# A change to a kernel

A Trainium2 kernel in Tile for eight cores. Each change is traced through the code before it is run; then its result is given, and at the end why.

## The inputs

From the reference program:

~~~python
D_MODEL = 2048
BATCH = 1
SEQ = 512
DEPTH = 1
N_MIXERS = 3
D_INNER = D_MODEL
DIFF_HEADS = 8
DIFF_QK_DIM = D_INNER // (2 * DIFF_HEADS)
DIFF_V_DIM = 2 * DIFF_QK_DIM
MOBA_HEADS = 16
MOBA_HEAD_DIM = D_INNER // MOBA_HEADS
MOBA_BLOCK = 256
MOBA_TOPK = 3
MOBA_Q_CHUNK = 32
FOX_HEADS = 16
FOX_HEAD_DIM = D_INNER // FOX_HEADS
FORGET_W_SCALE = 0.1
FORGET_B_MIN = 2.0
FORGET_B_MAX = 5.0
REL_BUCKETS = 32
REL_MAX_DIST = 128
REL_HEADS = 16
Q_BLOCK = 128
LN_EPS = 1e-5
RMS_EPS = 1e-5
NEG = -1e30
DN_ALPHA = (2.0 * DEPTH) ** 0.25
DN_BETA = (8.0 * DEPTH) ** -0.25
kernel_name = "hybrid_diff_moba_fox_deepnorm"
~~~

The reference program's inputs, by name, type and shape, before any split over the cores:

~~~text
x: bfloat16 [1, 512, 2048]
rel_bias: bfloat16 [32, 16]
w_in_0: bfloat16 [2048, 8192]
lam_q1_0: bfloat16 [128]
lam_k1_0: bfloat16 [128]
lam_q2_0: bfloat16 [128]
lam_k2_0: bfloat16 [128]
subln_g_0: bfloat16 [256]
w_out_0: bfloat16 [2048, 2048]
ln_g_0: bfloat16 [2048]
ln_b_0: bfloat16 [2048]
w_in_1: bfloat16 [2048, 8192]
w_out_1: bfloat16 [2048, 2048]
ln_g_1: bfloat16 [2048]
ln_b_1: bfloat16 [2048]
w_in_2: bfloat16 [2048, 8208]
b_f_2: bfloat16 [16]
w_out_2: bfloat16 [2048, 2048]
ln_g_2: bfloat16 [2048]
ln_b_2: bfloat16 [2048]
w_in_3: bfloat16 [2048, 8192]
lam_q1_3: bfloat16 [128]
lam_k1_3: bfloat16 [128]
lam_q2_3: bfloat16 [128]
lam_k2_3: bfloat16 [128]
subln_g_3: bfloat16 [256]
w_out_3: bfloat16 [2048, 2048]
ln_g_3: bfloat16 [2048]
ln_b_3: bfloat16 [2048]
~~~

## The kernel

This version passes the check below.

~~~python
import math
import ml_dtypes
import numpy as np
import concourse.bass as bass
from concourse import mybir
from concourse.libnrt import PhysicalAddress, get_dma_mask_from_physical, logical_to_physical_core_id
from concourse.masks import make_identity
ACT = mybir.ActivationFunctionType
ALU = mybir.AluOpType
BF = mybir.dt.bfloat16
U16 = mybir.dt.uint16
F32 = mybir.dt.float32
PSUM = bass.MemoryType.PSUM
GROUPS = [list(range(8))]
ALPHA = 2.0 ** 0.25
LAM_INIT = 0.8 - 0.6 * math.exp(0.0)
EPS = 1e-5
NEG = -1e30
def input_shard_spec():
    a = ("core_a", "core_b", "hbm")
    spec = {"rel_bias": (None, a)}
    for i in (1, 2, 3):
        spec[f"w_in_{i}"] = (a, None)
        spec[f"w_out_{i}"] = (a, None)
    return spec
def _bucket_onehot():
    m = np.arange(640)
    n = 511 - m
    nf = np.maximum(n, 1).astype(np.float32)
    large = 16 + (np.log(nf / np.float32(16)) / np.float32(math.log(128 / 16)) * np.float32(16)).astype(np.int32)
    bucket = np.where(n < 16, np.maximum(n, 0), np.minimum(large, 31))
    hot = np.zeros((33, 640), np.float32)
    hot[bucket, m] = 1.0
    hot[:32, n < 0] = 0.0
    hot[32, n < 0] = NEG
    return hot.astype(ml_dtypes.bfloat16)
class Schedule:
    def __init__(self):
        self.ops = []
    def add(self, name, eng, dur, deps, fn, prio):
        self.ops.append([name, eng, dur, deps, fn, prio, None])
        return self.ops[-1]
    def emit(self):
        free, todo = {}, list(self.ops)
        placed = []
        while todo:
            best = None
            for o in todo:
                if any(d[6] is None for d, _ in o[3]):
                    continue
                ready = max([d[6] + lat for d, lat in o[3]], default=0.0)
                start = max(ready, free.get(o[1], 0.0))
                key = (round(start, 4), o[5])
                if best is None or key < best[0]:
                    best = (key, start, o)
            _, start, o = best
            o[6] = start + o[2]
            free[o[1]] = o[6]
            todo.remove(o)
            placed.append((start, len(placed), o))
        for _, _, o in sorted(placed, key=lambda p: p[:2]):
            if o[4] is not None:
                o[4]()
        return placed
def kernel(tc, ins, outs):
    nc = tc.nc
    x, w_in, w_out, out = ins["x"], ins["w_in_0"], ins["w_out_0"], outs[0]
    ET = mybir.EngineType
    with (
        tc.tile_pool(name="sb", bufs=1) as sb,
        tc.tile_pool(name="wk", bufs=2) as wk,
        tc.tile_pool(name="ps", bufs=1, space=PSUM) as ps,
        tc.tile_pool(name="dr", bufs=1, space=bass.MemoryType.DRAM) as dr,
        tc.manual_schedule(engines={ET.PE, ET.Activation, ET.DVE, ET.Pool, ET.SP}),
    ):
        every = [sb.tile([128, 8, 256], BF, name=f"every{i}") for i in range(4)]
        rows = [sb.tile([128, 8, 256], BF, name=f"rows{i}") for i in range(4)]
        stats = [sb.tile([128, 8, 6], F32, name=f"stats{i}") for i in range(4)]
        xTr = [sb.tile([128, 8, 256], BF, name=f"xTr{j}") for j in range(3)]
        shared = [t[:] for t in every + rows + stats + xTr]
        with tc.collective(replica_groups=GROUPS, shared_outs=shared, sems=20) as cc:
            def gather(dst, src, sem):
                inc = cc.remote_dma_broadcast_einops(
                    dst[:], src, remote_sem=cc.sems[sem], repeat="R p f -> S p R f", local_sem=cc.sems[15]
                )
                arrivals.append(cc.wait_inc(cc.sems[sem], inc, acquire=[dst[:]]))
                sent.append(src)
            def to_first(dst, src, sem, last):
                sent.append(src)
                for arm in tc.SwitchCoreId([ET.Pool], n=256):
                    rank = arm.logical % 8
                    chip = arm.logical - rank
                    cores = [logical_to_physical_core_id(chip + r, arm.node_id_4) for r in range(8)]
                    masks = [get_dma_mask_from_physical(c, cores[0]) for c in cores]
                    to = PhysicalAddress.from_phys(cores[0], node_id=arm.node_id_4)
                    assert cores[rank] == int(arm) % 128 and to.rid == arm.pa.rid
                    if rank > 0:
                        cc.remote_dma(
                            dst[:, rank, :], src, remote_sem=cc.sems[sem if rank < 4 else sem + 8], pid=to.pnc, routing_id=to.rid,
                            dma_engine_mask=masks[rank], local_sem=cc.sems[15],
                        )
                    if last:
                        mine = 4 * masks[rank].bit_count() if rank > 0 else 0
                        done = 11 * nc.gpsimd.remote_dma_broadcast_local_sem_inc + mine
                        cc.wait_inc(cc.sems[15], done, acquire_for_writing=sent, block_collective=True)
                    if rank == 0:
                        cc.wait_inc(cc.sems[sem], sum(m.bit_count() for m in masks[1:4]), acquire=[dst[:, 0:4]])
                        cc.wait_inc(cc.sems[sem + 8], sum(m.bit_count() for m in masks[4:]), acquire=[dst[:, 4:8]])
            def after(later, earlier, reason):
                info = mybir.DependencyInfo(mybir.DependencyClass.Sync, mybir.DependencyReason.DATA)
                tc.add_manual_dep(later.ins, earlier.ins.name, info, reason=reason)
            def store(i, p0, p1, c0, c1, behind):
                if i == 3 and c0 == 4:
                    nop = nc.sync.nop()
                    for a in arrivals:
                        after(nop, a, "see the arrivals before the last store")
                for arm in tc.SwitchCoreId([ET.SP], n=256):
                    if arm.logical % 8 == 0:
                        dma = nc.sync.dma_start(
                            out=out[0, i * 128 + p0 : i * 128 + p1, c0 * 256 : c1 * 256],
                            in_=rows[i][p0:p1, c0:c1].rearrange("p a b -> p (a b)")
                        )
                        if behind is not None:
                            after(dma, behind, "keep this core's sends ahead of its stores")
            sent, arrivals = [], []
            _body(tc, nc, ins, x, w_in, w_out, out, sb, wk, ps, dr, every, rows, stats, xTr, gather, to_first, store)
def _body(tc, nc, ins, x, w_in, w_out, out, sb, wk, ps, dr, every, rows, stats, xTr, gather, to_first, store):
    xv = x[0].rearrange("(b p) d -> p b d", p=128)
    NL = 4
    korder = [0, 1, 2, 3] + [NL + 3 * m + j for j in range(3) for m in range(4)]
    ident = sb.tile([128, 128], BF, name="ident")
    make_identity(nc, ident[:])
    warm = sb.tile([128, 512], BF, name="warm")
    nc.vector.memset(warm[:], 0.0)
    nhalf = sb.tile([128, 1], F32, name="nhalf")
    nc.vector.memset(nhalf[:], -0.5)
    epst = sb.tile([128, 1], F32, name="epst")
    nc.vector.memset(epst[:], EPS)
    ones = sb.tile([128, 128], F32, name="ones")
    nc.vector.memset(ones[:], 1.0)
    tabl = sb.tile([33, 2], BF, name="tabl")
    nc.vector.memset(tabl[:], 1.0)
    xn = [sb.tile([128, 4, 256], BF, name=f"xn{c}") for c in range(NL // 2)]
    xo = sb.tile([128, 2, 384], BF, name="xo")
    wqk = [sb.tile([128, 2, 256], BF, name=f"wqk{kt}") for kt in range(16)]
    wv = [sb.tile([128, 2, 256], BF, name=f"wv{c}") for c in range(8)]
    wz = [sb.tile([128, 2, 256], BF, name=f"wz{c}") for c in range(8)]
    wo = sb.tile([128, 16, 256], BF, name="wo")
    lamv = sb.tile([128, 4], BF, name="lamv")
    subg = sb.tile([128, 2], BF, name="subg")
    xres = sb.tile([128, 4, 256], BF, name="xres")
    lng = sb.tile([128, 256], BF, name="lng")
    lnb = sb.tile([128, 256], BF, name="lnb")
    def load_wqk(kt):
        src = w_in[kt * 128 : (kt + 1) * 128, 0:4096].rearrange("p (c n) -> p c n", c=2)
        nc.sync.dma_start(out=wqk[kt][:], in_=src[:, :, bass.ds(col, 256)])
    def load_w2(dst, c, base):
        src = w_in[c * 256 : (c + 1) * 256, base : base + 2048].rearrange("(a p) n -> p a n", p=128)
        nc.sync.dma_start(out=dst[c][:], in_=src[:, :, bass.ds(col, 256)])
    def load_x(c, eng):
        eng.dma_start(out=xn[c][:], in_=xv[:, :, c * 256 : (c + 1) * 256])
    load_x(0, nc.scalar)
    hot_d = nc.inline_tensor(_bucket_onehot(), name="bucket_onehot")
    hot = sb.tile([33, 640], BF, name="hot")
    nc.scalar.dma_start(out=hot[:], in_=hot_d[:])
    nc.scalar.dma_start(out=tabl[0:32], in_=ins["rel_bias"][:, :])
    pid = nc.sync.partition_id()
    col = nc.sync.snap(pid * 256)
    half = nc.sync.snap(pid % 2)
    rowx = nc.sync.snap(half * 256)
    colx = nc.sync.snap((pid // 2) * 384 + NL * 128)
    nc.sync.dma_start(
        out=xo[:], in_=x[0][bass.ds(rowx, 256), bass.ds(colx, 384)].rearrange("(b p) d -> p b d", p=128)
    )
    load_wqk(0)
    load_wqk(1)
    load_x(1, nc.sync)
    for kt in korder[2:]:
        load_wqk(kt)
    for c in range(8):
        load_w2(wv, c, 4096)
    for c in range(8):
        load_w2(wz, c, 6144)
    wov = w_out[:, :].rearrange("(k p) n -> p k n", p=128)
    for c in range(4):
        nc.sync.dma_start(out=wo[:, 4 * c : 4 * c + 4, :], in_=wov[:, 4 * c : 4 * c + 4, bass.ds(col, 256)])
    nc.sync.dma_start(out=xres[:], in_=xv[:, :, bass.ds(col, 256)])
    nc.sync.dma_start(out=lng[:], in_=ins["ln_g_0"][bass.ds(col, 256)].partition_broadcast(128))
    nc.sync.dma_start(out=lnb[:], in_=ins["ln_b_0"][bass.ds(col, 256)].partition_broadcast(128))
    xTl = sb.tile([128, NL, 512], BF, name="xTl")
    acc = [ps.tile([128, 512], F32, name=f"acc{m}", tag=f"acc{m}") for m in range(4)]
    def xT(kt):
        if kt < NL:
            return xTl[:, kt, :]
        m, j = divmod(kt - NL, 3)
        return xTr[j][:, 2 * m : 2 * m + 2, :].rearrange("p h s -> p (h s)")
    def xTb(kt, i):
        if kt < NL:
            return xTl[:, kt, i * 128 : (i + 1) * 128]
        m, j = divmod(kt - NL, 3)
        return xTr[j][:, 2 * m + i // 2, (i % 2) * 128 : (i % 2) * 128 + 128]
    def big():
        return ps.tile([128, 512], F32, name="big", tag="big", bufs=2)
    def small(shape, dt):
        return ps.tile(shape, dt, name="small", tag="small", bufs=2)
    def transpose_x(dst, blocks, eng):
        pt = ps.tile([128, 512], BF, name="pxt", tag=("big", "small")[eng], bufs=2)
        for b, src in enumerate(blocks):
            nc.tensor.transpose(pt[:, b * 128 : (b + 1) * 128], src, ident[:])
        n = 128 * len(blocks)
        (nc.vector.tensor_copy if eng == 0 else nc.scalar.copy)(out=dst, in_=pt[:, 0:n])
    def qk_proj(kt):
        for m in range(4):
            nc.tensor.matmul(
                acc[m][:], wqk[kt][:, m // 2, (m % 2) * 128 : (m % 2) * 128 + 128], xT(kt),
                start=(kt == 0), stop=(kt == korder[15]),
            )
    def local_x(kt):
        lo = (kt % 2) * 128
        transpose_x(xTl[:, kt, :], [xn[kt // 2][:, b, lo : lo + 128] for b in range(4)], kt % 2)
    pw = small([128, 512], F32)
    for _ in range(5):
        nc.tensor.matmul(pw[:], warm[:, 0:128], warm[:], start=True, stop=True)
    local_x(0)
    local_x(1)
    for j in range(3):
        xTo = sb.tile([128, 256], BF, name=f"xTo{j}")
        transpose_x(xTo[:], [xo[:, b, j * 128 : (j + 1) * 128] for b in range(2)], j % 2)
        gather(xTr[j], xTo[:], 12 + j)
        if j == 0:
            qk_proj(0)
    for k, nm in enumerate(("lam_q1_0", "lam_k1_0", "lam_q2_0", "lam_k2_0")):
        nc.gpsimd.dma_start(out=lamv[:, k : k + 1], in_=ins[nm][:].rearrange("(p o) -> p o", o=1))
    nc.gpsimd.dma_start(out=subg[:], in_=ins["subln_g_0"][:].rearrange("(j p) -> p j", p=128))
    for kt in range(2, NL):
        local_x(kt)
        qk_proj(kt - 1)
    qk_proj(NL - 1)
    for kt in korder[NL : NL + 3]:
        qk_proj(kt)
    pa, pb = big(), small([128, 128], F32)
    nc.tensor.matmul(pa[0:2, :], tabl[:], hot[:, 0:512], start=True, stop=True)
    nc.tensor.matmul(pb[0:2, :], tabl[:], hot[:, 512:640], start=True, stop=True)
    bvec = sb.tile([2, 640], BF, name="bvec")
    nc.vector.tensor_copy(out=bvec[:, 0:512], in_=pa[0:2, :])
    nc.vector.tensor_copy(out=bvec[:, 512:640], in_=pb[0:2, :])
    scr = dr.tile([128 * 1280], BF, name="scr")
    copies = scr[:].rearrange("(o p h m) -> o p h m", o=1, p=128, h=2)
    bias = sb.tile([128, 2, 512], BF, name="bias")
    skew = scr[127 : 127 + 128 * 1279].rearrange("(p k) -> p k", p=128)
    for h in range(2):
        nc.gpsimd.dma_start(
            out=copies[:, :, h, :], in_=bvec[h : h + 1, :].unsqueeze(1).to_broadcast([1, 128, 640])
        )
    for h in range(2):
        nc.gpsimd.dma_start(out=bias[:, h, :], in_=skew[:, h * 640 : h * 640 + 512])
    for kt in korder[NL + 3 : 12]:
        qk_proj(kt)
    lamp = sb.tile([128, 2], F32, name="lamp")
    lamv2 = lamv[:].rearrange("p (a b) -> p a b", b=2)
    nc.vector.tensor_tensor(lamp[:].unsqueeze(2), lamv2[:, :, 0:1], lamv2[:, :, 1:2], ALU.mult)
    coef = sb.tile([128, 2], F32, name="coef")
    nc.vector.tensor_scalar(coef[:], subg[:], (1.0 - LAM_INIT) * 0.5 * 16.0, None, ALU.mult)
    plam = small([128, 2], F32)
    nc.tensor.matmul(plam[:], ones[:], lamp[:], start=True, stop=True)
    elam = sb.tile([128, 2], F32, name="elam")
    nc.scalar.activation(elam[:], plam[:], ACT.Exp)
    nlam = sb.tile([128, 1], F32, name="nlam")
    nc.vector.tensor_scalar(nlam[:], elam[:, 1:2], elam[:, 0:1], LAM_INIT, ALU.subtract, ALU.subtract)
    for kt in korder[12:]:
        qk_proj(kt)
    qT = sb.tile([128, 2, 512], BF, name="qT")
    kT = sb.tile([128, 2, 512], BF, name="kT")
    for h in range(2):
        nc.scalar.mul(out=qT[:, h, :], in_=acc[h][:], mul=128.0 ** -0.5)
        nc.vector.tensor_copy(out=kT[:, h, :], in_=acc[2 + h][:])
    sch = Schedule()
    pe, act, dve, pool, sp, dma = "PE", "ACT", "DVE", "POOL", "SP", "DMA"
    mm = 1.0 / 1950.0
    V = sb.tile([128, 4, 256], BF, name="V")
    psw = [ps.tile([128, 1024], BF, name=f"psw{b}", tag="small", bufs=2) for b in range(2)]
    pbig = [ps.tile([128, 512], F32, name=f"pbig{b}", tag="big", bufs=2) for b in range(2)]
    def t(shape, dt, name):
        return sb.tile(shape, dt, name=name)
    evac = sch.add("evac", act, 1.0, [], None, 0)
    sch_ops = {}
    def add(name, eng, dur, deps, fn, prio=5.0):
        sch_ops[name] = sch.add(name, eng, dur, [(sch_ops[d] if isinstance(d, str) else d, lat) for d, lat in deps], fn, prio)
    X = 0.15
    vseq = []
    order = "v0 v1 z0 v2 z1 v3 z2 z3".split()
    slot = {}
    for n, o in enumerate(order):
        slot[o] = n % 2
    def attention(i):
        W = (i + 1) * 128
        ssum = t([128, 2], F32, f"ssum{i}")
        L = [t([128, 512], F32, f"L{i}{h}") for h in range(2)]
        P = [t([128, 512], F32, f"P{i}{h}") for h in range(2)]
        mx = [t([128, 1], F32, f"mx{i}{h}") for h in range(2)]
        for h in (1, 0):
            S = acc[h]
            def f_s(h=h, S=S):
                nc.tensor.matmul(S[:, 0:W], qT[:, h, i * 128 : (i + 1) * 128], kT[:, h, 0:W], start=True, stop=True)
            def f_t(h=h, S=S):
                nc.vector.tensor_tensor_reduce(
                    L[h][:, 0:W], S[:, 0:W], bias[:, h, (3 - i) * 128 : 512], -1.0, 3e38, ALU.add, ALU.min, mx[h][:]
                )
            def f_e(h=h):
                nc.scalar.activation(
                    P[h][:, 0:W], L[h][:, 0:W], ACT.Exp, bias=mx[h][:], scale=-1.0, accum_out=ssum[:, h : h + 1]
                )
            prev = [(f"ttr{i-1}{h}", X)] if i else []
            add(f"S{i}{h}", pe, W * mm, [(evac, X)] + prev, f_s, 0.1 - 0.1 * h)
            add(f"ttr{i}{h}", dve, 0.07 + W * 1.04e-3, [(f"S{i}{h}", X + 0.05)], f_t, 2 + i - 0.1 * h)
            add(f"exp{i}{h}", act, 0.28 + W * 0.83e-3, [(f"ttr{i}{h}", X)], f_e, 2 + i - 0.1 * h)
        c = t([128, 1], F32, f"c{i}")
        r1 = t([128, 1], F32, f"r1{i}")
        e = t([128, 1], F32, f"e{i}")
        a = t([128, 512], BF, f"a{i}")
        aT = t([128, 512], BF, f"aT{i}")
        junk = t([128, 256], F32, f"junk{i}")
        ms = t([128, 1], F32, f"ms{i}")
        rstd = t([128, 1], F32, f"rstd{i}")
        on = t([128, 256], BF, f"on{i}")
        o = acc[2 + i % 2][:, 0:256]
        pa = psw[0][:, (i % 2) * 512 : (i % 2) * 512 + 512]
        po = psw[1][:, (i % 2) * 256 : (i % 2) * 256 + 256]
        pg = min(i + 1, 4)
        def f_c():
            nc.vector.scalar_tensor_tensor(c[:], ssum[:, 0:1], nlam[:], r1[:], ALU.mult, ALU.mult)
        def f_a():
            nc.vector.scalar_tensor_tensor(a[:, 0:W], P[1][:, 0:W], c[:], P[0][:, 0:W], ALU.mult, ALU.add)
        def f_e2():
            nc.vector.scalar_tensor_tensor(e[:], ssum[:, 0:1], 256.0 * EPS, ssum[:, 0:1], ALU.mult, ALU.mult)
        def f_trA():
            for b in range(i + 1):
                nc.tensor.transpose(pa[:, b * 128 : (b + 1) * 128], a[:, b * 128 : (b + 1) * 128], ident[:])
        def f_aT():
            nc.scalar.copy(out=aT[:, 0:W], in_=pa[:, 0:W])
        def f_att():
            for b in range(i + 1):
                nc.tensor.matmul(o, aT[:, b * 128 : (b + 1) * 128], V[:, b, :], start=(b == 0), stop=(b == i))
        def f_sq():
            nc.scalar.activation(junk[:], o, ACT.Square, accum_out=ms[:])
        def f_pow():
            nc.gpsimd.tensor_tensor(ms[:], ms[:], e[:], ALU.add)
            nc.gpsimd.tensor_tensor(rstd[:], ms[:], nhalf[:], ALU.pow)
        def f_norm():
            nc.vector.tensor_scalar(on[:], o, rstd[:], None, ALU.mult)
        def f_trO():
            for j in range(2):
                nc.tensor.transpose(po[:, j * 128 : (j + 1) * 128], on[:, j * 128 : (j + 1) * 128], ident[:])
        add(f"r{i}", dve, 0.08, [(f"exp{i}1", X)], lambda: nc.vector.reciprocal(r1[:], ssum[:, 1:2]), 1)
        add(f"c{i}", dve, 0.07, [(f"r{i}", X), (f"exp{i}0", X)], f_c, 1)
        add(f"a{i}", dve, 0.13 + W * 1.04e-3, [(f"c{i}", X)], f_a, 1)
        add(f"e{i}", dve, 0.07, [(f"a{i}", 0)], f_e2, 9)
        add(f"trA{i}", pe, W * mm, [(f"a{i}", X)] + ([(f"aT{i-1}", X)] if i else []), f_trA, 0)
        add(f"aT{i}", act, 0.06 + W * 0.83e-3, [(f"trA{i}", X + 0.05)], f_aT, 1)
        add(f"att{i}", pe, 2 * W * mm, [(f"aT{i}", X), (f"vev{i}", X)] + ([(f"norm{i-2}", X)] if i > 1 else []), f_att, 0)
        add(f"sq{i}", act, 0.36, [(f"att{i}", X + 0.05)], f_sq, 1)
        add(f"pow{i}", pool, 0.8, [(f"sq{i}", X), (f"e{i}", X)], f_pow, 1)
        add(f"norm{i}", dve, 0.39, [(f"pow{i}", X)], f_norm, 1)
        add(f"trO{i}", pe, 256 * mm, [(f"norm{i}", X)] + ([(f"og{i-1}", X)] if i else []), f_trO, 0)
        return po
    def project(name, last):
        kind, i = name[0], int(name[1])
        pb = pbig[slot[name]]
        free = [(last, X)] if last else []
        prev = free
        for n in range(32 if kind == "z" else 16):
            def f_v(kt=n):
                nc.tensor.matmul(
                    pb[:, 0:256], xTb(kt, i), wv[kt // 2][:, kt % 2, :], start=(kt == 0), stop=(kt == 15)
                )
            def f_z(j=n // 16, kt=n % 16):
                nc.tensor.matmul(
                    pb[:, j * 128 : (j + 1) * 128], wz[kt // 2][:, kt % 2, j * 128 : (j + 1) * 128], xTb(kt, i),
                    start=(kt == 0), stop=(kt == 15),
                )
            add(f"{name}_{n}", pe, (256 if kind == "v" else 128) * mm, prev + fill, f_v if kind == "v" else f_z, 3)
            prev = []
            fill[:] = [(f"{name}_{n}", 0)]
        end = fill[0][0]
        if kind == "v":
            add(f"vev{i}", act, 0.27, [(end, X + 0.05)], lambda: nc.scalar.copy(out=V[:, i, :], in_=pb[:, 0:256]), 0)
            return f"vev{i}"
        th = t([128, 256], F32, f"th{i}")
        zg = t([128, 256], F32, f"zg{i}")
        zgs[i] = zg
        add(f"th{i}", act, 0.27, [(end, X + 0.05)], lambda: nc.scalar.activation(th[:], pb[:, 0:256], ACT.Tanh, scale=0.5), 0)
        add(f"zg{i}", dve, 0.4, [(f"th{i}", X)],
            lambda: nc.vector.scalar_tensor_tensor(zg[:], th[:], 1.0, pb[:, 0:256], ALU.add, ALU.mult), 0)
        return f"zg{i}"
    def gate(i, po):
        gT = t([128, 256], BF, f"gT{i}")
        def f_og():
            for j in range(2):
                js = slice(j * 128, (j + 1) * 128)
                marks[f"og{i}"] = nc.vector.scalar_tensor_tensor(gT[:, js], po[:, js], coef[:, j : j + 1], zgs[i][:, js], ALU.mult, ALU.mult)
        add(f"og{i}", dve, 0.52, [(f"trO{i}", X + 0.05), (f"zg{i}", X)], f_og, 0)
        add(f"gs{i}", pool, 0.15, [(f"og{i}", X)], lambda: gather(every[i], gT[:], i), 0)
        add(f"ga{i}", dma, 1.456, [(f"gs{i}", 0.2)], None, 0)
    def out_proj(i):
        y = acc[(0, 1, 0, 3)[i]][:, 0:256]
        z = t([128, 256], F32, f"zr{i}")[:] if i < 3 else y
        st = t([128, 6], F32, f"st{i}")
        mv = t([128, 2], F32, f"mv{i}")
        rs = t([128, 1], F32, f"rs{i}")
        w = t([128, 256], F32, f"w{i}")
        fo = rows[i][:, 0, :]
        if i == 3:
            xa = t([128, 256], F32, "xa")
            xh = [t([128, 256], BF, f"xh{k}") for k in range(2)]
            def f_scale():
                nc.scalar.mul(out=xa[:], in_=xres[:, i, :], mul=ALPHA)
                nc.scalar.copy(out=xh[0][:], in_=xa[:])
            def f_res():
                for k in range(2):
                    nc.tensor.matmul(y, ident[:], xh[k][:], start=(k == 0), stop=False)
            add("scale", act, 0.8, [("sq2", 0)], f_scale, 8)
            add("split", dve, 0.35, [("scale", X)],
                lambda: nc.vector.tensor_tensor(xh[1][:], xa[:], xh[0][:], ALU.subtract), 8)
            add("res", pe, 0.27, [("split", X), ("norm3", X)], f_res, 3.5)
        for k in range(16):
            def f_op(k=k):
                nc.tensor.matmul(
                    y, every[i][:, k // 2, (k % 2) * 128 : (k % 2) * 128 + 128], wo[:, k, :],
                    start=(k == 0 and i < 3), stop=(k == 15),
                )
            deps = [(f"ga{i}", 0.3)] + ([(f"zr{i-2}", X)] if i > 1 else [("res", 0)] if i == 3 else []) if k == 0 else [(f"op{i}_{k-1}", 0)]
            add(f"op{i}_{k}", pe, 256 * mm, deps, f_op, OP_PRIO[i] - k * 0.01)
        def f_zr():
            if i < 3:
                nc.vector.scalar_tensor_tensor(z, xres[:, i, :], ALPHA, y, ALU.mult, ALU.add)
            marks[f"zr{i}"] = nc.vector.bn_stats(st[:], z)
        add(f"zr{i}", dve, 0.8 if i < 3 else 0.34, [(f"op{i}_15", X + 0.05)], f_zr, 0)
        add(f"ss{i}", pool, 0.15, [(f"zr{i}", X)], lambda: gather(stats[i], st[:], 4 + i), 0)
        add(f"sa{i}", dma, 0.068, [(f"ss{i}", 0.2)], None, 0)
        def f_rs():
            nc.gpsimd.tensor_scalar(rs[:], mv[:, 1:2], EPS, None, ALU.add)
            nc.gpsimd.tensor_tensor(rs[:], rs[:], nhalf[:], ALU.pow)
        add(f"mv{i}", dve, 0.12, [(f"sa{i}", 0.2)], lambda: nc.vector.bn_aggr(mv[:], stats[i][:].rearrange("p a b -> p (a b)")), 0)
        if i == 0:
            add(f"rs{i}", pool, 0.78, [(f"mv{i}", X)], f_rs, 0)
        else:
            add(f"sd{i}", act, 0.2, [(f"mv{i}", X), ("tab", 0)],
                lambda: nc.scalar.activation(rs[:], mv[:, 1:2], ACT.Sqrt, bias=epst[:]), 0)
            add(f"rs{i}", dve, 0.08, [(f"sd{i}", X)], lambda: nc.vector.reciprocal(rs[:], rs[:]), 0)
        add(f"w{i}", dve, 0.4, [(f"mv{i}", X)],
            lambda: nc.vector.scalar_tensor_tensor(w[:], z, mv[:, 0:1], lng[:], ALU.subtract, ALU.mult), 0)
        def f_fo():
            marks[f"fo{i}"] = nc.vector.scalar_tensor_tensor(fo, w[:], rs[:], lnb[:], ALU.mult, ALU.add)
        add(f"fo{i}", dve, 0.4, [(f"rs{i}", X), (f"w{i}", X)], f_fo, 0)
        add(f"rw{i}", pool, 0.6, [(f"fo{i}", X)], lambda: to_first(rows[i], fo, (8, 9, 10, 11)[i], i == 3), 0)
        add(f"ra{i}", dma, 0.3, [(f"rw{i}", 0.2)], None, 0)
    fill, zgs, marks = [], [None] * 4, {}
    OP_PRIO = [2.5, 4, 4, 4]
    last = {}
    for n, o in enumerate(order):
        if n >= 2:
            prev = last[order[n - 2]]
        else:
            prev = None
        last[o] = project(o, prev)
    for i in range(4):
        po = attention(i)
        gate(i, po)
    tab = t([128, 1], F32, "tab")
    add("tab", act, 1.5, [("th3", 0), ("sq3", 0)], lambda: nc.scalar.activation(tab[:], epst[:], ACT.Sqrt), 0)
    for i in range(4):
        out_proj(i)
    stores = [
        (0, 0, 64, 0, 8, None), (0, 64, 128, 0, 8, "og2"),
        (1, 0, 128, 0, 4, "zr3"), (1, 0, 128, 4, 8, None), (2, 0, 128, 0, 4, None), (2, 0, 128, 4, 8, None),
        (3, 0, 128, 0, 4, None), (3, 0, 128, 4, 8, None),
    ]
    for n, (i, p0, p1, c0, c1, hold) in enumerate(stores):
        add(f"os{n}", sp, 0.38, [(f"ra{i}", 1.0)] + ([(hold, X)] if hold else []),
            lambda a=(i, p0, p1, c0, c1), hold=hold: store(*a, marks.get(hold)), n * 0.1)
        add(f"oa{n}", dma, 0.0114 * (p1 - p0) * (c1 - c0) / 8, [(f"os{n}", 0.65)], None, 0)
    sch.emit()
~~~

## The check

Each version is built for the chip and then run in the instruction-level simulator with its race detector on. The run must end, and the outputs must be finite and agree with the reference within bounds. A version can fail by a data race, a semaphore race, a deadlock, NaN or inf, wrong values, a read of memory that it has not written, or a refusal by the build. The simulator fills memory that was never written with NaN and refuses most reads of bytes that still belong to an earlier tile. Tile gives a tile its slot at its first write; tiles of one tag take their slots in the order in which the code first writes them, while other ready work may be reordered; a deadlock over slots is found when the kernel is built.

## Change 1, to the kernel above

~~~diff
--- before.py
+++ after.py
@@ -85,8 +85,8 @@
                 )
                 arrivals.append(cc.wait_inc(cc.sems[sem], inc, acquire=[dst[:]]))
                 sent.append(src)
-            def to_first(dst, src, sem, last):
-                sent.append(src)
+            def to_first(dst, parts, sem, last):
+                sent.append(dst[:, 0, :])
                 for arm in tc.SwitchCoreId([ET.Pool], n=256):
                     rank = arm.logical % 8
                     chip = arm.logical - rank
@@ -94,18 +94,19 @@
                     masks = [get_dma_mask_from_physical(c, cores[0]) for c in cores]
                     to = PhysicalAddress.from_phys(cores[0], node_id=arm.node_id_4)
                     assert cores[rank] == int(arm) % 128 and to.rid == arm.pa.rid
-                    if rank > 0:
+                    for lo, hi in parts if rank > 0 else ():
                         cc.remote_dma(
-                            dst[:, rank, :], src, remote_sem=cc.sems[sem if rank < 4 else sem + 8], pid=to.pnc, routing_id=to.rid,
+                            dst[:, rank, lo:hi], dst[:, 0, lo:hi], remote_sem=cc.sems[sem if rank < 4 else sem + 8], pid=to.pnc, routing_id=to.rid,
                             dma_engine_mask=masks[rank], local_sem=cc.sems[15],
                         )
                     if last:
-                        mine = 4 * masks[rank].bit_count() if rank > 0 else 0
+                        mine = (3 + len(parts)) * masks[rank].bit_count() if rank > 0 else 0
                         done = 11 * nc.gpsimd.remote_dma_broadcast_local_sem_inc + mine
                         cc.wait_inc(cc.sems[15], done, acquire_for_writing=sent, block_collective=True)
                     if rank == 0:
-                        cc.wait_inc(cc.sems[sem], sum(m.bit_count() for m in masks[1:4]), acquire=[dst[:, 0:4]])
-                        cc.wait_inc(cc.sems[sem + 8], sum(m.bit_count() for m in masks[4:]), acquire=[dst[:, 4:8]])
+                        n = len(parts)
+                        cc.wait_inc(cc.sems[sem], sum(n * m.bit_count() for m in masks[1:4]), acquire=[dst[:, 0:4]])
+                        cc.wait_inc(cc.sems[sem + 8], sum(n * m.bit_count() for m in masks[4:]), acquire=[dst[:, 4:8]])
             def after(later, earlier, reason):
                 info = mybir.DependencyInfo(mybir.DependencyClass.Sync, mybir.DependencyReason.DATA)
                 tc.add_manual_dep(later.ins, earlier.ins.name, info, reason=reason)
@@ -449,10 +450,14 @@
             add(f"rs{i}", dve, 0.08, [(f"sd{i}", X)], lambda: nc.vector.reciprocal(rs[:], rs[:]), 0)
         add(f"w{i}", dve, 0.4, [(f"mv{i}", X)],
             lambda: nc.vector.scalar_tensor_tensor(w[:], z, mv[:, 0:1], lng[:], ALU.subtract, ALU.mult), 0)
+        parts = [(0, 256)] if i < 3 else [(0, 128), (128, 256)]
         def f_fo():
-            marks[f"fo{i}"] = nc.vector.scalar_tensor_tensor(fo, w[:], rs[:], lnb[:], ALU.mult, ALU.add)
+            for lo, hi in parts:
+                marks[f"fo{i}"] = nc.vector.scalar_tensor_tensor(
+                    fo[:, lo:hi], w[:, lo:hi], rs[:], lnb[:, lo:hi], ALU.mult, ALU.add
+                )
         add(f"fo{i}", dve, 0.4, [(f"rs{i}", X), (f"w{i}", X)], f_fo, 0)
-        add(f"rw{i}", pool, 0.6, [(f"fo{i}", X)], lambda: to_first(rows[i], fo, (8, 9, 10, 11)[i], i == 3), 0)
+        add(f"rw{i}", pool, 0.6, [(f"fo{i}", X)], lambda: to_first(rows[i], parts, (8, 9, 10, 11)[i], i == 3), 0)
         add(f"ra{i}", dma, 0.3, [(f"rw{i}", 0.2)], None, 0)
     fill, zgs, marks = [], [None] * 4, {}
     OP_PRIO = [2.5, 4, 4, 4]
~~~

### Trace

1. The diff, hunk by hunk.
   - `to_first(dst, parts, sem, last)`: the `src` argument goes, and `sent` receives `dst[:, 0, :]` in its place. Buffer: `rows[i]`, bf16 [128, 8, 256].
   - The single remote DMA under `rank > 0` becomes a loop over `parts`, slicing source and destination columns `lo:hi`. Semaphores: `sem`, `sem + 8` and local 15.
   - `mine` goes from 4 masks to `3 + len(parts)` masks; this touches the threshold on semaphore 15.
   - The two arrival waits on rank 0 are multiplied by `n = len(parts)`.
   - `out_proj`: `parts` is one range for i < 3 and two for i = 3. `f_fo` loops over it on DVE, touching `rows[i][:, 0, :]`, `w`, `rs` and `lnb`.
   - The `rw{i}` lambda passes `parts` instead of `fo`.
   - No tile, pool, PSUM tag or slot is added.

2. Source bytes. The old source was `fo = rows[i][:, 0, :]`, and the old call was `to_first(rows[i], fo, ...)`. The new source is `dst[:, 0, lo:hi]` with `dst = rows[i]`. For i = 0, 1, 2 the range is 0:256, so the access is the same 512 bytes per partition. For i = 3 the two sources are columns 0:128 and 128:256 of slot 0, whose union is the old source. `sent.append(dst[:, 0, :])` names the same region as `sent.append(src)` did.

3. Does each byte exist before its send? For i = 3, `f_fo` runs twice. Trip 1 writes `fo[:, 0:128]` from `w[:, 0:128]`, the scalar `rs[:]` and `lnb[:, 0:128]`; trip 2 does the same for 128:256. `w` was written whole, as [128, 256], by `w3`. `rs` was written by the reciprocal in `rs3`, and `lnb` was loaded whole at the start. The schedule gives `rw3` the dependency `("fo3", X)`, so both DVE instructions are traced before either send. The first DMA reads bytes of the first write and the second DMA reads bytes of the second. Tile tracks both read-after-write pairs across DVE and the Pool queue, so no unwritten column is sent.

4. Legality of the new DVE operands. `fo` is already an access pattern, and slicing one again is ordinary here (`po[:, js]`, `xv[:, :, ...]`). Shapes are [128, 128] for output, `w` and `lnb`, with a [128, 1] scalar. All four lie in SBUF and start at partition 0, so the quadrant condition in the Trainium skill's VectorE page, two SBUF inputs starting in different quadrants, is not met. The bf16 column offset of 128 elements is 256 bytes, and the F32 offset in `w` is 512 bytes; both are multiples of the element size. The two instructions write disjoint halves and neither reads the other's output, so neighbours on DVE add no hazard.

5. Destination of the sends. Rank r writes `dst[:, r, 0:128]` and `dst[:, r, 128:256]` in rank 0's `rows[3]`. Rank 1 covers bytes 512 to 767 and 768 to 1023 of each partition; rank 4 covers 2048 to 2303 and 2304 to 2559; rank 7 covers 3584 to 3839 and 3840 to 4095, the end of the 4096-byte row. Ranges are disjoint between ranks and between the two parts. Can the two DMAs of one rank, which are not ordered with each other, corrupt each other? They name no common destination byte and neither reads what the other writes, so the missing order does not matter to the addressed bytes. The DMA page warns that a transfer below 512 B is a read-modify-write. The new runs are 256 bytes. It lists this under line rate; whether a neighbouring half could be disturbed in the simulator the Trainium skill does not say, and a small doubt stays. The check models named accesses, and those are disjoint.

6. Arrival semaphores. Let b[r] be `masks[r].bit_count()`. For i = 3, `sem` is 11 and `sem + 8` is 19, within `sems=20`. Ranks 1 to 3 each issue two DMAs that add b[r] to semaphore 11, a total of 2(b1 + b2 + b3). The wait is `sum(n * m.bit_count() for m in masks[1:4])` with n = 2, the same total. Ranks 4 to 7 give 2(b4 + b5 + b6 + b7) on 19, and the wait asks for that. For i = 0, n = 1 leaves the old totals on 8 and 16. Can an intermediate value meet the wait? The threshold is the sum of every increment ever sent to that semaphore, so it is reached only when all six (or eight) DMAs have landed in full. No other call uses 11 or 19: the gathers use 0 to 3, 4 to 7 and 12 to 14.

7. Local semaphore 15. The gathers number three for `xTr`, four for `every` and four for `stats`, which agrees with the constant 11. A rank r > 0 issues one send for each of i = 0, 1, 2, and two for i = 3: 5·b[r]. `mine = (3 + len(parts)) * b[r]` with `len(parts) == 2` is 5·b[r]. Rank 0 sends none, since `parts if rank > 0 else ()` parses as one conditional iterable, and its `mine` is 0. The old 4·b[r] was three plus one.
   Is everything counted issued before the wait? The wait sits after the loop inside the call for i = 3, so both last sends precede it on Pool. The earlier calls are earlier by the schedule: the durations and dependencies of `rw{i}` and `gs`/`ss` are unchanged, so the emitted order is that of the passing version. The wait therefore neither falls short nor passes early, and no increment comes after it.

8. Acquisition on rank 0. `acquire=[dst[:, 0:4]]` covers slot 0, where now two DVE writes stand instead of one. Both were traced before it, and the region overlaps both, so the order between DVE and this wait covers each half. The store of `rows[3]` columns 0:4 follows the acquisition and `fo`; the store of 4:8 reads only arrivals guarded by semaphore 19.

9. Names and closures. `parts` is local to each `out_proj(i)` call, so the deferred `f_fo` and the `rw` lambda see their own list. `n` inside `to_first` is defined in the rank 0 branch before its use. `marks["fo3"]` now holds the second instruction, but the stores hold only on `og2` and `zr3`, so no dependency changes. No `src` remains in `to_first`; `gather` still has its own.

10. Values. Each column of `fo` is computed from the same column of `w` and `lnb` and the same `rs`, so splitting leaves every result unchanged. The mean and variance come from `mv`, which is not split.

11. Forecast. No fault was found. The riskiest new access is the second send of slot 0, columns 128:256, together with its extra increments. It is closed by the multiplied waits `n * m.bit_count()` and by `(3 + len(parts))`, both matching the sends exactly. The remaining doubt is how the builder treats two remote DMAs with shorter runs; the printed lines give no reason for a refusal. The version is expected to pass.

Verdict before the run: it passes the check (chance of passing: 91 in 100).

### Result

The version passed the check.

## Why change 1 passed

A near version read memory that it had not written, or went out of bounds:

~~~text
concourse.bass_interp.WorkerFailure: Worker process crashed during simulation: 1 (exit code 1)
Worker 1 raised RuntimeError: Attempt to read data for sbuf tensor rows0_111 (id: 10) accessed memory that's partially uninitialized
~~~

From that version to this one (the hunks that bear on the fault; one other is left out):

~~~diff
--- before.py
+++ after.py
@@ -95,16 +95,17 @@
                     to = PhysicalAddress.from_phys(cores[0], node_id=arm.node_id_4)
                     assert cores[rank] == int(arm) % 128 and to.rid == arm.pa.rid
-                    if rank > 0:
+                    for lo, hi in parts if rank > 0 else ():
                         cc.remote_dma(
-                            dst[:, rank, 0:128], src[:, 0:128], remote_sem=cc.sems[sem if rank < 4 else sem + 8], pid=to.pnc, routing_id=to.rid,
+                            dst[:, rank, lo:hi], dst[:, 0, lo:hi], remote_sem=cc.sems[sem if rank < 4 else sem + 8], pid=to.pnc, routing_id=to.rid,
                             dma_engine_mask=masks[rank], local_sem=cc.sems[15],
                         )
                     if last:
-                        mine = 4 * masks[rank].bit_count() if rank > 0 else 0
+                        mine = (3 + len(parts)) * masks[rank].bit_count() if rank > 0 else 0
                         done = 11 * nc.gpsimd.remote_dma_broadcast_local_sem_inc + mine
                         cc.wait_inc(cc.sems[15], done, acquire_for_writing=sent, block_collective=True)
                     if rank == 0:
-                        cc.wait_inc(cc.sems[sem], sum(m.bit_count() for m in masks[1:4]), acquire=[dst[:, 0:4]])
-                        cc.wait_inc(cc.sems[sem + 8], sum(m.bit_count() for m in masks[4:]), acquire=[dst[:, 4:8]])
+                        n = len(parts)
+                        cc.wait_inc(cc.sems[sem], sum(n * m.bit_count() for m in masks[1:4]), acquire=[dst[:, 0:4]])
+                        cc.wait_inc(cc.sems[sem + 8], sum(n * m.bit_count() for m in masks[4:]), acquire=[dst[:, 4:8]])
             def after(later, earlier, reason):
                 info = mybir.DependencyInfo(mybir.DependencyClass.Sync, mybir.DependencyReason.DATA)
@@ -450,8 +451,12 @@
         add(f"w{i}", dve, 0.4, [(f"mv{i}", X)],
             lambda: nc.vector.scalar_tensor_tensor(w[:], z, mv[:, 0:1], lng[:], ALU.subtract, ALU.mult), 0)
+        parts = [(0, 256)] if i < 3 else [(0, 128), (128, 256)]
         def f_fo():
-            marks[f"fo{i}"] = nc.vector.scalar_tensor_tensor(fo, w[:], rs[:], lnb[:], ALU.mult, ALU.add)
+            for lo, hi in parts:
+                marks[f"fo{i}"] = nc.vector.scalar_tensor_tensor(
+                    fo[:, lo:hi], w[:, lo:hi], rs[:], lnb[:, lo:hi], ALU.mult, ALU.add
+                )
         add(f"fo{i}", dve, 0.4, [(f"rs{i}", X), (f"w{i}", X)], f_fo, 0)
-        add(f"rw{i}", pool, 0.6, [(f"fo{i}", X)], lambda: to_first(rows[i], fo, (8, 9, 10, 11)[i], i == 3), 0)
+        add(f"rw{i}", pool, 0.6, [(f"fo{i}", X)], lambda: to_first(rows[i], parts, (8, 9, 10, 11)[i], i == 3), 0)
         add(f"ra{i}", dma, 0.3, [(f"rw{i}", 0.2)], None, 0)
     fill, zgs, marks = [], [None] * 4, {}
~~~

The riskiest place is coverage. Rank 0's stores read all 256 columns of each `rows[i][p0:p1, c0:c1]`, while slots 1 to 7 hold only what peers send. `for lo, hi in parts if rank > 0 else ():` sends `dst[:, 0, lo:hi]` into `dst[:, rank, lo:hi]`, and `parts = [(0, 256)] if i < 3 else [(0, 128), (128, 256)]` makes the union the whole slot for every `i`.

The near version sent `dst[:, rank, 0:128]` from `src[:, 0:128]` for every `i`, with one send and counts that matched it. So its waits were met, yet columns 128:256 of slots 1 to 7 on rank 0 were never written. The message, `rows0_111` "partially uninitialized", fits; the reader is likely the first store of `rows[0]`, since the message does not name it.

The second send also needs counts. Rank 0 expects `n * m.bit_count()` per peer, and each peer expects `(3 + len(parts))` masks on semaphore 15 besides the 11 broadcasts. Those totals equal all increments sent, so the store's acquire waits for both halves. The rule, that a count shows arrival but not coverage, comes from the code and the message.

The trace in hindsight. Steps 5 to 7 decided it: disjoint destinations whose union is the slot, two sends per peer at `i == 3`, and matching totals (six DMAs on semaphore 11, eight on 19, 5·b[r] plus 11 broadcasts on 15). Recounted, these hold. Step 8's reading of the acquire as ordering the store fits its `cc.wait_inc`, which, without `block_collective=True`, only declares the count. Its phrase "the order between DVE and this wait" is loose: on rank 0 that call executes nothing, and it is the store, as a later reader of the acquired slots, that waits for the count. Step 7 rested the send order on the passing version's schedule; unchanged durations and dependencies support that. The pass settles the doubt that the builder might refuse two shorter sends. The doubt in step 5, read-modify-write below 512 B, is settled only for the simulator; on a chip it is not run.

To carry over. When a remote send is split or narrowed, check that the sent ranges together cover everything the receiver later reads and does not write itself, and separately that the arrival and local totals equal the mask bits summed over all the sends. A count that is met does not show that every byte was written.
